# A change to a kernel

A Trainium2 kernel in raw Bass. Each change is traced through the code before it is run; then its result is given, and at the end why.

## The inputs

From the reference program:

~~~python
D_MODEL = 1024
BATCH = 1
SEQ = 256
DEPTH = 2
DEC_BATCH = 8
DEC_SEQ = 4
PAST_LEN = 2048
PAGE_SIZE = 128
MIX = D_MODEL
HEAD_DIM = 64
A_W = MIX // 4
B_W = (3 * MIX) // 8
C_W = MIX - A_W - B_W
A_DK = HEAD_DIM
A_DV = HEAD_DIM
A_HEADS = A_W // A_DV
B_BD = HEAD_DIM
B_BLOCKS = B_W // B_BD
C_DK = HEAD_DIM
C_DV = HEAD_DIM
C_HEADS = C_W // C_DV
LRU_C = 8.0
CONV_W = 4
CHUNK = 64
DN_CONV_CH = 2 * C_HEADS * C_DK + C_W
IN_SPLITS = (A_HEADS * A_DK, A_HEADS * A_DK, A_W, A_W, B_W, B_W,
             C_HEADS * C_DK, C_HEADS * C_DK, C_W, C_W, C_HEADS, C_HEADS)
N_IN = sum(IN_SPLITS)
PEER_HEADS = 8
PEER_DQ = 128
PEER_NKEYS = 128
PEER_TOPK = 16
PEER_N = PEER_NKEYS * PEER_NKEYS
PEER_BLOCK = 256
EPS = 1e-6
kernel_name = 'hymba_hgrn2_rglru_gdn_peer_step'
~~~

The reference program's inputs, by name, type and shape:

~~~text
x_prompt: float32 [1, 256, 1024]
x_sample: float32 [8, 4, 1024]
state_hgrn: float32 [2, 8, 4, 64, 64]
state_lru_h: float32 [2, 8, 384]
state_lru_conv: float32 [2, 8, 3, 384]
state_dn: float32 [2, 8, 6, 64, 64]
state_dn_conv: float32 [2, 8, 3, 1152]
c_prompt: float32 [1, 1024]
c_sample: float32 [8, 1024]
w_ada: float32 [2, 1024, 6144]
b_ada: float32 [2, 6144]
norm1_g: float32 [2, 1024]
norm2_g: float32 [2, 1024]
w_in: float32 [2, 1024, 3340]
lb_param: float32 [2, 256]
a_norm_g: float32 [2, 64]
lru_conv_w: float32 [2, 4, 384]
lru_conv_b: float32 [2, 384]
lru_wa: float32 [2, 6, 64, 64]
lru_ba: float32 [2, 384]
lru_wx: float32 [2, 6, 64, 64]
lru_bx: float32 [2, 384]
lru_L: float32 [2, 384]
dn_conv_w: float32 [2, 4, 1152]
dn_A_log: float32 [2, 6]
dn_dt_bias: float32 [2, 6]
dn_norm_g: float32 [2, 64]
w_out: float32 [2, 1024, 1024]
peer_wq: float32 [2, 1024, 1024]
peer_k1: float32 [2, 128, 64]
peer_k2: float32 [2, 128, 64]
peer_u: float32 [2, 16384, 1024]
peer_v: float32 [2, 16384, 1024]
final_norm_g: float32 [1024]
~~~

## The kernel

This version passes the check below. Parts that the changes do not touch are left out, as marked.

~~~python
from contextlib import ExitStack, contextmanager
import concourse.bass as bass
from concourse import mybir
F32 = mybir.dt.float32
BF16 = mybir.dt.bfloat16
F32R = mybir.dt.float32r
U32 = mybir.dt.uint32
ALU = mybir.AluOpType
ACT = mybir.ActivationFunctionType
AX = mybir.AxisListType.X
ds = bass.ds
P = 128
D = 1024
KD = D // P
DEPTH = 2
NP = 256
NB, NS = 8, 4
NT = NP + NB * NS
EPS = 1e-6
HD = 64
CONV = 4
A_PAIRS, B_TILES, C_PAIRS = 2, 3, 3
C_HEADS = 6
HEADS, NKEYS, TOPK = 8, 128, 16
RING = 3
PARTS = 3
IN_TILES = 26
SECTIONS = (3, 4, 2, 5, 0, 1)
# ... lines 29 to 32 left out
T_IN = 0
T_BETA = T_IN + IN_TILES
T_LOCAL0 = T_BETA + 1
T_GATE = T_LOCAL0 + LOCAL_T[0]
T_LOCAL1 = T_GATE + 1
T_HGRN = T_LOCAL1 + LOCAL_T[1]
T_OUT = T_HGRN + HGRN_T
T_QUERY = T_OUT + KD
# ... lines 41 to 46 stand in the diff
SIGM_Z = [2, 3]
GELU_Z = [11, 12, 13]
# ... lines 49 to 54 left out
SW = NP + NB * SS
SMALL = {}
_at = 0
# ... lines 58 to 64 stand in the diff
SMALL_W = _at
MIXC = {}
_at = 0
for _name, _n in (("block_ones", P), ("levels", 7 * P), ("tri", P), ("tri_s", 32), ("neg", P), ("neg_s", 32),
                  ("batch_cols", NB * 32), ("batch_rows", NB), ("block_rows", P // 8),
                  ("head_sum", 6 * 12), ("head_spread", 6 * P)):
# ... lines 71 to 77 stand in the diff
                  ("p_dc", 9 * 3), ("s_dc", 9 * NB * 3)):
    OUTS[_name] = (_at, _at + _n)
# ... lines 80 to 84 left out
    def __init__(self, eng, sem, base=0):
        self.eng, self.sem, self.base, self.n = eng, sem, base, 0
# ... lines 87 to 90 left out
class Steps:
    def __init__(self, eng, sem):
        self.eng, self.sem, self.n = eng, sem, 0
# ... lines 94 to 97 left out
    def wait(self, n):
        self.eng.wait_ge(self.sem, n)
# ... lines 100 to 102 left out
class Area:
    def __init__(self, tensor, at=0):
        self.tensor, self.at = tensor, at
    def take(self, *shape, dtype=None):
        n = 1
        for s in shape:
            n *= s
        ap = self.tensor[:, self.at:self.at + n]
        self.at += n
        assert self.at <= self.tensor.shape[1]
        if dtype is not None:
            ap = ap.bitcast(dtype)
        names = "abcd"[:len(shape)]
        if len(shape) > 1:
            ap = ap.rearrange(f"p ({' '.join(names)}) -> p {' '.join(names)}", **dict(zip(names, shape)))
        return ap
def spread(ap, axis, n):
    ap = ap.unsqueeze(axis)
    shape = list(ap.shape)
    shape[axis] = n
    return ap.broadcast_to(shape)
def batched(ap):
    return ap.rearrange("p k (b s) -> p k b s", b=NB)
@contextmanager
def signals(nc, names):
    with ExitStack() as ctx:
        sems = {n: ctx.enter_context(nc.semaphore(n)) for n in names.split()}
        yield sems
        for s in sems.values():
            nc.sync.sem_clear(s)
        nc.all_engine_barrier()
class Memory:
    def __init__(self, nc, ctx):
        def sb(name, shape, dtype=F32):
            return ctx.enter_context(nc.sbuf_tensor(name, shape, dtype))
# ... lines 138 to 140 left out
        self.keep = sb("keep", [P, KEEP_W])
        self.small = sb("small", [P, SMALL_W])
        self.mod = sb("mod", [P, 6 * KD, 1 + NB])
        self.gain = sb("gain", [P, 2, KD, 1 + NB])
# ... lines 145 to 159 stand in the diff
        self.zact = a.take(14, NT)
        self.tok = a.take(3, 2 * C_HEADS)
# ... lines 162 to 168 left out
        self.after_local = a.at
        self.xb = a.take(B_TILES, XW)
# ... lines 171 to 178 stand in the diff
        self.best = t.take(2 * HEADS, TOPK)
        self.besti = t.take(2 * HEADS, TOPK, dtype=U32)
        self.bestf = t.take(2 * HEADS, TOPK)
        self.pos = t.take(HEADS * TOPK, dtype=U32)
# ... lines 183 to 188 stand in the diff
        return self.mixc[:, MIXC[name][0]:MIXC[name][1]]
    def out(self, name):
        return self.outs[:, OUTS[name][0]:OUTS[name][1]]
    def tile(self, n):
        return self.ring[:, n % RING, :].rearrange("p (k n) -> p k n", k=KD)
    def wait_tile(self, eng, n):
# ... lines 195 to 202 left out
def load_many(eng, m, stream, l, first, end):
    turns = (end - first) // RING
# ... lines 205 to 210 left out
def scale_shift(steps, m, which, ready):
# ... lines 212 to 214 left out
    at = product(0)
    for k in range(KD):
        hs = m.h[:, k, NP:NT].rearrange("p (b s) -> p b s", b=NB)
        steps.wait(at)
        gained = steps(v.tensor_tensor(hs, hs, spread(m.gain[:, which, k, 1:], 2, NS), ALU.mult))
        v.tensor_scalar(m.h[:, k, 0:NP], m.h[:, k, 0:NP], m.gain[:, which, k, 0:1], m.mod[:, shift + k, 0:1],
                        ALU.mult, ALU.add).then_inc(ready, 1)
        if k + 1 < KD:
            at = product(k + 1)
# ... lines 224 to 236 stand in the diff
    act.activation(m.square[:, k, :], m.x[:, k, :], ACT.Square).then_inc(ready, 1)
def sum_column(pe, m, k, out):
    return pe.matmul(out, m.ones, m.square[:, k, :], start=(k == 0), stop=(k == KD - 1))
def root_of_mean(act, m, sums):
    return act.activation(m.rms[:, :], sums, ACT.Sqrt, bias=m.eps, scale=1.0 / D)
# ... lines 242 to 250 left out
    eng.activation(m.parts[:, q % PARTS, 0, :], half_tile(m, t, half), ACT.Copy).then_inc(s["hi_ready"], 1)
def split_low(eng, m, s, first, g, j, half):
    t, q = first + j, 2 * j + half
    eng.wait_ge(s["hi_ready"], g * 2 * RING + (q + 1))
    eng.tensor_tensor(m.parts[:, q % PARTS, 1, :], half_tile(m, t, half), m.parts[:, q % PARTS, 0, :].bitcast(F32),
                      ALU.subtract).then_inc(m.done[t % RING] if half else s["lo_ready"], 1)
def wait_low(eng, m, s, first, g, j, half):
    t = first + j
    if half:
        eng.wait_ge(m.done[t % RING], g + (t // RING + 1))
    else:
# ... lines 262 to 274 stand in the diff
        for k in range(KD // 2):
            kk = half * KD // 2 + k
# ... lines 277 to 287 stand in the diff
def ada_product(pe, m, k, tile, ps):
    for j in range(4):
        mm = pe.matmul(ps[32 * j:32 * j + 32, 0:2 * P], m.cond[:, k, :], tile[:, 2 * P * j:2 * P * (j + 1)],
                       start=(k == 0), stop=(k == KD - 1))
# ... lines 292 to 294 left out
    for half in range(2):
        out = ps[:, 2 * P + 36 * half:2 * P + 36 * (half + 1)].rearrange("p (j c) -> p j c", j=4)
        mm = pe.matmul(out, rows[:, half * P:(half + 1) * P], corner, start=True, stop=True)
# ... lines 298 to 310 left out
def norm_gain(link, m, which, norm=None):
# ... lines 312 to 314 left out
def setup_block(nc, m, stream, x_in, c_in, keep_in):
    names = ("cond_loaded keep_loaded x_loaded cond_ready step squares_ready sums_ready root_ready rows_ready rows_out "
             "cols_ready cols_out")
    with signals(nc, names) as s, signals(nc, "ada_loaded0 ada_loaded1 ada_loaded2 ada_loaded3") as loaded, \
            nc.psum_tensor("ps_first", [P, 2, 512], F32) as ps, nc.psum_tensor("ps_sum", [P, 512], F32) as ps_sum, \
# ... lines 320 to 322 left out
        rows = Area(m.big, 2 * KD * D).take(2, 2 * P)
        first = KD * SECTIONS.index(0)
# ... lines 325 to 377 left out
def project_block(nc, m, l, hr, stream, small_in, mixc_in, state_in):
    names = ("small_loaded mixc_loaded states_loaded "
             "h_ready step z_out pads_ready hi_ready lo_ready parts_used h_hi h_lo")
    with signals(nc, names) as s, nc.psum_tensor("ps_z", [P, 4, 512], F32) as ps_z, \
            nc.psum_tensor("ps_tok", [P, 512], F32) as tok_ps, nc.Block() as block:
# ... lines 383 to 394 left out
            act.sem_inc(s["parts_used"], PARTS)
# ... lines 396 to 435 left out
        def _(v):
            steps = Steps(v, s["step"])
            def low(k):
                v.wait_ge(s["h_hi"], k + 1)
                v.tensor_tensor(hr[:, 1, k, :], m.h[:, k, :], hr[:, 0, k, :].bitcast(F32), ALU.subtract).then_inc(s["h_lo"], 1)
# ... lines 441 to 450 left out
        @block.tensor
        def _(pe):
# ... lines 453 to 459 stand in the diff
                for k in range(KD):
                    mm = pe.matmul(tok_ps[0:b - a, 12 * t:12 * t + 12], m.h[:, k, a:b], w[:, k, 0:12],
                                   start=(k == 0), stop=(k == KD - 1))
            mm.then_inc(m.done[T_BETA % RING], 1)
def local_block(nc, m, l, stream, ps_mod):
# ... lines 465 to 467 left out
    with signals(nc, names) as s, nc.psum_tensor("ps_q", [P, 6, 512], F32) as ps, nc.Block() as block:
# ... lines 469 to 487 left out
        rows = f.take(2 * P)
# ... lines 489 to 653 left out
def hgrn_block(nc, m, l, stream, ps_mod):
    C = 8
    BLOCKS = NP // C
# ... lines 657 to 661 left out
    with signals(nc, names) as s, nc.psum_tensor("ps_sums", [P, 3, 512], F32) as ps_sums, \
            nc.psum_tensor("ps_outer", [P, 4, 512], F32) as ps_outer, nc.Block() as block:
        f = Area(m.big, m.after_local)
        lb = f.take(A_PAIRS)
# ... lines 666 to 672 stand in the diff
        qt = f.take(A_PAIRS, NT)
# ... lines 674 to 681 left out
        after = f.take(A_PAIRS, BLOCKS, HD)
# ... lines 683 to 849 left out
            link(ve.tensor_scalar(lb, lb, m.par("lb_on"), None, ALU.mult))
# ... lines 851 to 919 left out
def delta_block(nc, m, l):
# ... lines 921 to 925 left out
    with signals(nc, names) as s, nc.psum_tensor("ps_1", [P, 1024], F32) as ps1, \
            nc.psum_tensor("ps_2", [P, 1024], F32) as ps2, nc.psum_tensor("ps_3", [P, 1024], F32) as ps3, \
            nc.psum_tensor("ps_4", [P, 1024], F32) as ps4, nc.Block() as block:
# ... lines 929 to 952 left out
        state = f.take(C_PAIRS, HD)
# ... lines 954 to 1208 left out
def output_block(nc, m, l, hr, stream, small_out, state_out):
# ... lines 1210 to 1213 left out
    HALF = KD // 2
    with signals(nc, names) as s, nc.psum_tensor("ps_w", [P, 8, 512], F32) as ps, nc.Block() as block:
        f = Area(m.big, m.free)
        sq = f.take(5, NT)
        tmp = f.take(KD, NB * NS)
# ... lines 1219 to 1228 left out
        def _(act):
# ... lines 1230 to 1232 left out
            act.activation(norm, ps[0:12, 4, 0:NT], ACT.Sqrt, bias=m.eps[0:12, :], scale=1.0 / HD).then_inc(s["root_ready"], 1)
            for k in range(KD):
                act.wait_ge(s["x_ready"], 2 * k + 2)
                square_column(act, m, k, s["squares2"])
            act.wait_ge(s["sums2"], 1)
# ... lines 1238 to 1244 stand in the diff
                    act.wait_ge(s["query_ready"], i + 1)
                else:
                    m.wait_done(act, T_QUERY + KD - 1)
                act.activation(m.query[:, h, :], ps[:, h, 0:NT], ACT.Copy).then_inc(s["query_out"], 1)
        @block.vector
        def _(v):
# ... lines 1251 to 1253 left out
            def gated(n):
                t = tiles[n]
                gate = m.zact[:, 6 + t, :] if t < 2 else m.zact[:, 11 + t - 5, :]
# ... lines 1257 to 1266 left out
            steps = Steps(v, s["step"])
# ... lines 1268 to 1273 left out
            v.wait_ge(s["x_ready"], 2 * KD)
            v.wait_ge(s["root2"], 1)
            inverse = steps(v.reciprocal(m.rms[:, :], m.rms[:, :]))
            steps.wait(inverse)
            for k in scale_shift(steps, m, 1, s["h_ready"]):
                pass
# ... lines 1280 to 1286 stand in the diff
            def half_product(half, first, end):
                for i in range(first, end):
# ... lines 1289 to 1328 left out
            for k in range(KD):
# ... lines 1330 to 1332 left out
                for i in range(HEADS):
                    h = (i + 1) % HEADS
                    mm = pe.matmul(ps[:, h, 0:NT], m.ring[:, t % RING, h * P:(h + 1) * P], m.h[:, k, :],
                                   start=(k == 0), stop=(k == KD - 1))
                    if k == KD - 1 and i < HEADS - 1:
# ... lines 1338 to 1348 stand in the diff
        def _(sp):
            load_many(sp, m, stream, l, T_U + RING, T_V + RING)
        @block.tensor
# ... lines 1352 to 1369 stand in the diff
            act.sem_inc(s["act_out"], RING)
# ... lines 1371 to 1381 stand in the diff
                gelu(g, j)
                split_high(act, m, s, T_U, g, j + 2, 1)
# ... lines 1384 to 1387 left out
            scores(1)
            tile(0, 0)
# ... lines 1390 to 1398 stand in the diff
        def _(pool):
# ... lines 1400 to 1421 stand in the diff
                link(v.tensor_tensor(c, spread(b[:, 0, :, :], 3, TOPK), spread(b[:, 1, :, :], 2, TOPK), ALU.add))
                score = m.sel[r, 2, tt, :].rearrange("p (h k) -> p h k", h=HEADS)
# ... lines 1424 to 1431 stand in the diff
                    link(v.tensor_copy(m.posf[r, :], m.posp[r, :]))
                    link(v.tensor_tensor(m.hit[r, :, :], spread(m.posf[r, :], 2, TOPK), spread(m.iota[r, 0:TOPK], 1, HEADS * TOPK),
                                         ALU.is_equal))
                    keys = m.bestf[r, side * HEADS:(side + 1) * HEADS, :]
# ... lines 1436 to 1461 stand in the diff
                act.activation(second[:, g, :, :], second[:, g, :, :], ACT.Square).then_inc(s["square_ready"], 1)
                act.wait_ge(s["square_ready"], q)
                act.activation(second[:, g, :, :], second[:, g, :, :], ACT.Relu, bias=m.ones[:, 0:1], scale=-1.0).then_inc(
# ... lines 1465 to 1469 left out
        def _(pe):
            pe.sem_inc(s["gate_ps"], SETS)
            for kind in range(3):
# ... lines 1473 to 1480 stand in the diff
                    pe.wait_ge(s["weighted"], i * SETS + (g + 1))
                    pe.wait_ge(s["second_ready"], i * SETS + (g + 1))
                    for c in range(GROUP):
                        if c % 2 == 0:
                            pe.wait_ge(s["first_ready"], i * (TURN // 2) + (g * GROUP // 2 + c // 2 + 1))
# ... lines 1486 to 1488 left out
        def _(pool):
            pool.wait_ge(s["turned_out"], 3)
            with pool.Fori(0, TURNS) as i:
                for g in range(SETS):
                    pool.wait_ge(s["gate_ps"], i * SETS + (g + 1))
                    pool.tensor_tensor(second[:, g, :, :], spread(m.iota, 1, GROUP),
                                       spread(selT[:, 1, ds(i * TURN + g * GROUP, GROUP)], 2, P),
                                       ALU.subtract).then_inc(s["distance_ready"], 1)
# ... lines 1497 to 1506 stand in the diff
                set_ = g % SETS
                v.wait_ge(s["gate_ps"], i * SETS + (g + 1))
# ... lines 1509 to 1517 left out
                v.tensor_tensor(a, a, ps_g[:, g, :, :].rearrange("p t e -> p e t"), ALU.mult).then_inc(s["weighted"], 1)
# ... lines 1519 to 1523 left out
            for g in range(SETS):
# ... lines 1525 to 1549 stand in the diff
                    hi, lo = part(m, 2 * j + half, 0), part(m, 2 * j + half, 1)
                    pe.wait_ge(s["hi_ready"], g * 2 * RING + (2 * j + half + 1))
                    for side in range(2):
# ... lines 1553 to 1571 stand in the diff
            act.sem_inc(s["parts_used"], PARTS)
            def tile(g, j):
                act.wait_ge(s["parts_used"], g * 2 * RING + (2 * j + PARTS - 2))
# ... lines 1575 to 1595 stand in the diff
            v.memset(zeros[:, :], 0.0).then_inc(s["zeroed"], 1)
# ... lines 1597 to 1607 stand in the diff
    with signals(nc, "y_ready saved") as s, nc.Block() as block:
# ... lines 1609 to 1614 left out
        def _(sp):
            for q in range(4):
                k = slice(2 * q, 2 * q + 2)
# ... lines 1618 to 1624 stand in the diff
        with nc.Fori(0, DEPTH) as l:
            with nc.sbuf_tensor("x_parts", [P, 2, KD, NT], F32R) as hr:
                project_block(nc, m, l, hr, stream, small_in, mixc_in, state_in)
            with nc.psum_tensor("ps_mod", [P, 512], F32) as ps_mod:
# ... lines 1629 to 1639 stand in the diff
        final_block(nc, m, y_out)
def host_layout(a):
# ... lines 1642 to 1646 left out
    stream = np.zeros((DEPTH, TILES, P, D), f)
    for n, section in enumerate(SECTIONS):
        rows = a["w_ada"].reshape(DEPTH, KD, P, 6, D)[:, :, :, section]
# ... lines 1650 to 1653 left out
    gate = stream[:, T_GATE].reshape(DEPTH, P, 8, P)
    for g, name in enumerate(("lru_wa", "lru_wx")):
        for t in range(B_TILES):
            for r in range(2):
                rows = slice(r * HD, (r + 1) * HD)
# ... lines 1659 to 1664 left out
    small = np.zeros((DEPTH, P, SMALL_W), f)
    def put(name, value):
        small[:, :, SMALL[name][0]:SMALL[name][1]] = value
# ... lines 1668 to 1672 left out
    first = np.concatenate([bias[0][:, :2 * KD], feat(a["norm1_g"])[0]], 1)
# ... lines 1674 to 1683 left out
    put("a_log", a["dn_A_log"][:, None, :])
    put("dt_bias", a["dn_dt_bias"][:, None, :])
# ... lines 1686 to 1691 stand in the diff
        put(name, a[key].reshape(DEPTH, NB, CONV - 1, n, P).transpose(0, 4, 3, 1, 2).reshape(DEPTH, P, -1))
    mixc = np.zeros((P, MIXC_W), f)
# ... lines 1694 to 1710 left out
    for n in range(6):
        for r in range(2):
# ... lines 1713 to 1725 stand in the diff
def host_outputs(r):
    import numpy as np
# ... lines 1728 to 1753 left out
~~~

## The check

Each version is built for the chip and then run in the instruction-level simulator with its race detector on. The run must end, and the outputs must be finite and agree with the reference within bounds. A version can fail by a data race, a semaphore race, a deadlock, NaN or inf, wrong values, a read of memory that it has not written, or a refusal by the build. The simulator fills memory that was never written with NaN and refuses most reads of bytes that still belong to an earlier tile. The race detector takes semaphore waits and drains, with what follows from them, as order. Queue order serves between TensorE's matmuls and transposes, except in the row-tile case below; on another engine it does not order a compute instruction's write after an earlier compute instruction's read, whatever the distance. It also counts as data races, when nothing orders them, two engines on one PSUM bank and 32-partition quadrant, reads included; two matmuls from different row tiles of one tiling mode into one bank and quadrant; and two Pool instructions in which different Q7 cores both read or both write the same 16 partitions, the cores being counted from each operand's start partition. A wait on an engine's compute instruction covers its earlier compute instructions. Most reads of SBUF or PSUM bytes last written under another tensor's name are refused, padding included.

## Change 1, to the kernel above

~~~diff
--- before.py
+++ after.py
@@ -41,6 +41,8 @@
 T_U = T_QUERY + KD
 T_V = T_U + NKEYS
 TILES = T_V + NKEYS
+TOPK_TILES = 90
+BIG = 36736
 OUT_K = (2, 3, 4, 0, 1, 5, 6, 7)
 SILU_Z = [0, 1, 6, 7, 23, 24, 25]
 PLAIN_Z = [4, 5, 8, 9, 10, 14, 15, 16, 17, 18, 19, 20, 21, 22]
@@ -58,7 +60,7 @@
 for _name, _n in (("norm1", KD), ("norm2", KD), ("b_ada", 6 * KD), ("lru_w", B_TILES * CONV), ("lru_b", B_TILES),
                   ("dn_w", 9 * CONV), ("ba", B_TILES), ("bx", B_TILES), ("lru_L", B_TILES), ("a_norm", 1),
                   ("dn_norm", 1), ("a_log", C_HEADS), ("dt_bias", C_HEADS), ("final", KD), ("lb", DEPTH * A_PAIRS),
-                  ("lb_on", 1), ("keys", NKEYS), ("lru_h", B_TILES * NB),
+                  ("lb_on", 1), ("keys", NKEYS), ("row_base", 2), ("lru_h", B_TILES * NB),
                   ("lru_conv", B_TILES * NB * (CONV - 1)), ("dn_conv", 9 * NB * (CONV - 1))):
     SMALL[_name] = (_at, _at + _n)
     _at += _n
@@ -71,7 +73,11 @@
     MIXC[_name] = (_at, _at + _n)
     _at += _n
 MIXC_W = _at
-KEEP_W = 3 * P + 1 + 3 * KD
+NSAMP = NB * NS
+FOLD = P // NSAMP
+SLOTS = HEADS * TOPK // FOLD
+KEEP_W = 3 * P + 1 + 3 * KD + NSAMP
+TOPK_GROUPS = ((0, P), (P, P), (NP, NSAMP))
 OUTS = {}
 _at = 0
 for _name, _n in (("p_h", B_TILES), ("s_h", B_TILES * NB), ("p_lc", B_TILES * 3), ("s_lc", B_TILES * NB * 3),
@@ -145,15 +151,17 @@
         self.cond = sb("cond", [P, KD, COND])
         self.rms = sb("rms", [P, NT])
         self.sel = sb("sel", [P, 3, 3, HEADS * TOPK])
-        self.big = sb("big", [P, NKEYS * NT])
-        self.act = self.big[:, :].rearrange("p (e t) -> p e t", t=NT)
+        self.big = sb("big", [P, BIG])
+        self.act = self.big[:, 0:NKEYS * NP].rearrange("p (e t) -> p e t", t=NP)
         self.ident = self.keep[:, 0:P]
         self.ones = self.keep[:, P:2 * P]
         self.iota = self.keep[:, 2 * P:3 * P]
         self.eps = self.keep[:, 3 * P:3 * P + 1]
         self.first_bias = self.keep[:, 3 * P + 1:3 * P + 1 + 2 * KD]
-        self.first_norm = self.keep[:, 3 * P + 1 + 2 * KD:KEEP_W]
+        self.first_norm = self.keep[:, 3 * P + 1 + 2 * KD:3 * P + 1 + 3 * KD]
+        self.folded = self.keep[:, 3 * P + 1 + 3 * KD:KEEP_W]
         self.loaded = [ctx.enter_context(nc.semaphore(f"tile_loaded{i}")) for i in range(RING)]
+        self.fetched = [ctx.enter_context(nc.semaphore(f"row_fetched{i}")) for i in range(2)]
         self.done = [ctx.enter_context(nc.semaphore(f"tile_done{i}")) for i in range(RING)]
         a = Area(self.big)
         self.mixc = a.take(MIXC_W)
@@ -171,8 +179,8 @@
         self.xc = a.take(9, XW)
         self.square = a.take(KD, NT)
         self.free = a.at
-        self.h = Area(self.big, NKEYS * NT - KD * NT).take(KD, NT)
-        t = Area(self.big, 80 * NT)
+        self.h = Area(self.big, BIG - KD * NT).take(KD, NT)
+        t = Area(self.big, TOPK_TILES * NP)
         self.query = t.take(HEADS, NT)
         self.score = t.take(3, 2 * HEADS, NKEYS)
         self.cand = t.take(HEADS, TOPK * TOPK)
@@ -183,6 +191,13 @@
         self.posp = t.take(HEADS * TOPK, dtype=U32)
         self.posf = t.take(HEADS * TOPK)
         self.hit = t.take(HEADS * TOPK, TOPK)
+        t = Area(self.big, NKEYS * NP)
+        self.rows = t.take(2, D)
+        self.tokens = t.take(D)
+        self.u_row = t.take(SLOTS, dtype=U32)
+        self.v_row = t.take(SLOTS, dtype=U32)
+        self.weight = t.take(SLOTS)
+        self.dot = t.take(SLOTS)
     def par(self, name):
         return self.small[:, SMALL[name][0]:SMALL[name][1]]
     def mix(self, name):
@@ -224,13 +239,15 @@
         steps.wait(gained)
         v.tensor_tensor(hs, hs, spread(m.mod[:, shift + k, 1:], 2, NS), ALU.add).then_inc(ready, 1)
         yield k
+def residual_prompt(v, m, which, k, psum, ready):
+    gate = (3 * which + 2) * KD + k
+    v.scalar_tensor_tensor(m.x[:, k, 0:NP], psum, m.mod[:, gate, 0:1], m.x[:, k, 0:NP], ALU.mult, ALU.add).then_inc(ready, 1)
 def residual(steps, m, which, k, psum, tmp, ready):
     v, gate = steps.eng, (3 * which + 2) * KD + k
     t = tmp[:, k, :].rearrange("p (b s) -> p b s", b=NB)
     gated = steps(v.tensor_tensor(t, psum[:, NP:NT].rearrange("p (b s) -> p b s", b=NB),
                                   spread(m.mod[:, gate, 1:], 2, NS), ALU.mult))
-    v.scalar_tensor_tensor(m.x[:, k, 0:NP], psum[:, 0:NP], m.mod[:, gate, 0:1], m.x[:, k, 0:NP],
-                           ALU.mult, ALU.add).then_inc(ready, 1)
+    residual_prompt(v, m, which, k, psum[:, 0:NP], ready)
     steps.wait(gated)
     v.tensor_tensor(m.x[:, k, NP:NT], m.x[:, k, NP:NT], tmp[:, k, :], ALU.add).then_inc(ready, 1)
 def square_column(act, m, k, ready):
@@ -262,13 +279,17 @@
         eng.wait_ge(s["lo_ready"], g * RING + (j + 1))
 def each_tile(eng, first, end, body):
     assert first % RING == 0
-    turns = end // RING
-    with eng.Fori(first // RING, turns) as g:
+    start, turns = first // RING, end // RING
+    if turns - start == 1:
         for j in range(RING):
-            body(g, j)
+            body(start, j)
+    elif turns > start:
+        with eng.Fori(start, turns) as g:
+            for j in range(RING):
+                body(g, j)
     for n in range(turns * RING, end):
         body(turns, n % RING)
-def split_product(pe, m, s, first, g, j, hr, out, columns=None):
+def split_product(pe, m, s, first, g, j, hr, out, tokens, columns=None):
     for half in range(2):
         hi, lo = part(m, 2 * j + half, 0), part(m, 2 * j + half, 1)
         pe.wait_ge(s["hi_ready"], g * 2 * RING + (2 * j + half + 1))
@@ -277,11 +298,11 @@
             if columns is not None:
                 pe.wait_ge(columns, kk + 1)
             for side in range(2):
-                pe.matmul(out, hi[:, k, :], hr[:, side, kk, :], start=(kk + side == 0), stop=False)
+                pe.matmul(out, hi[:, k, :], hr[:, side, kk, 0:tokens], start=(kk + side == 0), stop=False)
         wait_low(pe, m, s, first, g, j, half)
         for k in range(KD // 2):
             kk = half * KD // 2 + k
-            mm = pe.matmul(out, lo[:, k, :], hr[:, 0, kk, :], start=False, stop=(kk == KD - 1))
+            mm = pe.matmul(out, lo[:, k, :], hr[:, 0, kk, 0:tokens], start=False, stop=(kk == KD - 1))
         mm.then_inc(s["parts_used"], 1)
 def ada_index(i):
     return T_LOCAL0 + i if i < LOCAL_T[0] else T_LOCAL1 + i - LOCAL_T[0]
@@ -453,7 +474,7 @@
             for n in range(IN_TILES):
                 if n >= 4:
                     pe.wait_ge(s["z_out"], n - 3)
-                split_product(pe, m, s, T_IN, 0, n, hr, ps_z[:, n % 4, 0:NT], s["h_lo"] if n == 0 else None)
+                split_product(pe, m, s, T_IN, 0, n, hr, ps_z[:, n % 4, 0:NT], NT, s["h_lo"] if n == 0 else None)
             m.wait_tile(pe, T_BETA)
             w = m.tile(T_BETA)
             for t, (a, b) in enumerate(((0, 128), (128, 256), (256, 288))):
@@ -666,7 +687,7 @@
         omlb = f.take(A_PAIRS)
         gate = [None] + [f.take(A_PAIRS, NT) for _ in range(1, C)]
         key = f.take(A_PAIRS, NT)
-        q = f.take(A_PAIRS, NT)
+        q = m.zact[:, 9:11, :]
         start0 = f.take(A_PAIRS, NT)
         start1 = f.take(A_PAIRS, NT)
         since = f.take(A_PAIRS, NT)
@@ -1238,7 +1259,7 @@
             root_of_mean(act, m, ps[:, 0, 0:NT]).then_inc(s["root2"], 1)
             for k in range(KD):
                 act.wait_ge(s["h_ready"], 2 * k + 2)
-                act.activation(hr[:, 0, k, :], m.h[:, k, :], ACT.Copy).then_inc(s["h_hi"], 1)
+                act.activation(hr[:, 0, k, :], m.h[:, k, 0:NP], ACT.Copy).then_inc(s["h_hi"], 1)
             for i in range(HEADS):
                 h = (i + 1) % HEADS
                 if i < HEADS - 1:
@@ -1280,7 +1301,7 @@
             v.wait_ge(s["h_ready"], 2 * KD)
             for k in range(KD):
                 v.wait_ge(s["h_hi"], k + 1)
-                last = steps(v.tensor_tensor(hr[:, 1, k, :], m.h[:, k, :], hr[:, 0, k, :].bitcast(F32), ALU.subtract))
+                last = steps(v.tensor_tensor(hr[:, 1, k, :], m.h[:, k, 0:NP], hr[:, 0, k, :].bitcast(F32), ALU.subtract))
             steps.wait(last)
         @block.tensor
         def _(pe):
@@ -1338,11 +1359,8 @@
                         mm.then_inc(s["query_ready"], 1)
                 mm.then_inc(m.done[t % RING], 1)
 def experts_block(nc, m, l, hr, stream):
-    TT = 96
-    TURNS = NKEYS // RING
-    HALF = TURNS * 5 // 8
-    assert HALF * RING <= 80
-    names = "step score_ps score_out found act_out hi_ready lo_ready parts_used"
+    assert TOPK_TILES % RING == 0
+    names = "step score_ps score_out found act_out hi_ready lo_ready parts_used tokens_ps tokens_out folded"
     with signals(nc, names) as s, nc.psum_tensor("ps_s", [P, 2048], F32) as ps_s, \
             nc.psum_tensor("ps_u", [P, RING, 512], F32) as ps_u, nc.Block() as block:
         @block.sync
@@ -1352,18 +1370,24 @@
         def _(pe):
             def tile(g, j):
                 pe.wait_ge(s["act_out"], g * RING + (j + 1))
-                split_product(pe, m, s, T_U, g, j, hr, ps_u[:, j, 0:NT])
+                split_product(pe, m, s, T_U, g, j, hr, ps_u[:, j, 0:NP], NP)
             assert RING == 3
-            for tt in range(3):
+            for tt, (t0, n) in enumerate(TOPK_GROUPS):
                 if tt:
                     pe.wait_ge(s["score_out"], tt)
                 for h in range(HEADS):
                     for side in range(2):
                         r, c = side * 64, (side * HEADS + h) * NKEYS
-                        mm = pe.matmul(ps_s[0:TT, c:c + NKEYS], m.query[r:r + 64, h, tt * TT:(tt + 1) * TT],
+                        mm = pe.matmul(ps_s[0:n, c:c + NKEYS], m.query[r:r + 64, h, t0:t0 + n],
                                        m.par("keys")[r:r + 64, :], start=True, stop=True)
                 mm.then_inc(s["score_ps"], 1)
                 tile(0, tt)
+            pe.wait_ge(s["score_out"], 3)
+            for k in range(KD):
+                for q in range(FOLD):
+                    mm = pe.matmul(ps_s[q * NSAMP:(q + 1) * NSAMP, k * P:(k + 1) * P], m.h[:, k, NP:NT], m.ident,
+                                   start=True, stop=True)
+            mm.then_inc(s["tokens_ps"], 1)
             each_tile(pe, RING, NKEYS, tile)
         @block.scalar
         def _(act):
@@ -1371,11 +1395,12 @@
             act.sem_inc(s["parts_used"], PARTS)
             def scores(tt):
                 act.wait_ge(s["score_ps"], tt + 1)
-                act.activation(m.score[0:TT, tt, :, :].rearrange("p a b -> p (a b)"), ps_s[0:TT, :], ACT.Copy).then_inc(
+                n = TOPK_GROUPS[tt][1]
+                act.activation(m.score[0:n, tt, :, :].rearrange("p a b -> p (a b)"), ps_s[0:n, :], ACT.Copy).then_inc(
                     s["score_out"], 1)
             def gelu(g, j):
                 act.wait_ge(s["parts_used"], g * 2 * RING + (2 * (j + 1) + PARTS))
-                act.activation(m.act[:, ds(g * RING + j, 1), :].squeeze(1), ps_u[:, j, 0:NT],
+                act.activation(m.act[:, ds(g * RING + j, 1), :].squeeze(1), ps_u[:, j, 0:NP],
                                ACT.Gelu_apprx_tanh).then_inc(s["act_out"], 1)
             def tile(g, j):
                 split_high(act, m, s, T_U, g, j + 2, 0)
@@ -1390,9 +1415,11 @@
             scores(2)
             tile(0, 1)
             tile(0, 2)
-            each_tile(act, RING, HALF * RING, tile)
+            each_tile(act, RING, TOPK_TILES, tile)
             act.wait_ge(s["found"], 3)
-            each_tile(act, HALF * RING, NKEYS - 2, tile)
+            act.wait_ge(s["tokens_ps"], 1)
+            act.activation(m.tokens, ps_s[:, 0:D], ACT.Copy).then_inc(s["tokens_out"], 1)
+            each_tile(act, TOPK_TILES, NKEYS - 2, tile)
             for n in (NKEYS - 2, NKEYS - 1):
                 gelu(n // RING, n % RING)
         @block.gpsimd
@@ -1400,22 +1427,24 @@
             def tile(g, j):
                 for half in range(2):
                     split_low(pool, m, s, T_U, g, j, half)
-            each_tile(pool, 0, NKEYS, tile)
+            def first_half(g, j):
+                split_low(pool, m, s, T_U, g, j, 0)
+            each_tile(pool, 0, TOPK_TILES, tile)
+            each_tile(pool, TOPK_TILES, NKEYS, first_half)
         @block.vector
         def _(v):
             link = Chain(v, s["step"])
-            sides = m.score[0:TT, :, :, :]
-            r = slice(0, TT)
             def top16(values, best, index):
                 link(v.max(best[:, 0:8], values))
                 v.max_index(index[:, 0:8], best[:, 0:8], values)
                 link(v.match_replace(values, best[:, 0:8], values, -3.4e38))
                 link(v.max(best[:, 8:16], values))
                 link(v.max_index(index[:, 8:16], best[:, 8:16], values))
-            for tt in range(3):
+            for tt, (_, rows) in enumerate(TOPK_GROUPS):
+                r = slice(0, rows)
                 v.wait_ge(s["score_out"], tt + 1)
                 for n in range(2 * HEADS):
-                    top16(sides[:, tt, n, :], m.best[r, n, :], m.besti[r, n, :])
+                    top16(m.score[r, tt, n, :], m.best[r, n, :], m.besti[r, n, :])
                 link(v.tensor_copy(m.bestf[r, :, :], m.besti[r, :, :]))
                 b = m.best[r, :, :].rearrange("p (s h) k -> p s h k", s=2)
                 c = m.cand[r, :, :].rearrange("p h (a b) -> p h a b", a=TOPK)
@@ -1424,8 +1453,9 @@
                 pos = m.pos[r, :].rearrange("p (h k) -> p h k", h=HEADS)
                 for h in range(HEADS):
                     top16(m.cand[r, h, :], score[:, h, :], pos[:, h, :])
+                v.wait_ge(s["tokens_ps"], 1)
                 link(v.tensor_tensor(m.posf[r, :].rearrange("p (h k) -> p h k", h=HEADS), score,
-                                     score[:, :, 0:1].broadcast_to([TT, HEADS, TOPK]), ALU.subtract))
+                                     score[:, :, 0:1].broadcast_to([rows, HEADS, TOPK]), ALU.subtract))
                 link(v.tensor_copy(m.sel[r, 2, tt, :], m.posf[r, :]))
                 for side, op, arg in ((0, ALU.logical_shift_right, 4), (1, ALU.bitwise_and, 15)):
                     link(v.tensor_single_scalar(m.posp[r, :], m.pos[r, :], arg, op))
@@ -1436,26 +1466,44 @@
                     hit = m.hit[r, :, :].rearrange("p (h k) a -> p h k a", h=HEADS)
                     link(v.tensor_tensor(hit, hit, spread(keys, 2, TOPK), ALU.mult))
                     link(v.tensor_reduce(m.sel[r, side, tt, :], m.hit[r, :, :], AX, ALU.add))
-                v.sem_inc(s["found"], 1)
+                if tt < 2:
+                    v.sem_inc(s["found"], 1)
+            r = slice(0, NSAMP)
+            first, second = m.sel[r, 0, 2, :], m.sel[r, 1, 2, :]
+            base = m.par("row_base")
+            link(v.scalar_tensor_tensor(m.posf[r, :], first, float(NKEYS), second, ALU.mult, ALU.add))
+            link(v.tensor_scalar(m.posf[r, :], m.posf[r, :], base[r, 0:1], None, ALU.add))
+            for q in range(FOLD):
+                v.tensor_copy(m.u_row[q * NSAMP:(q + 1) * NSAMP, :], m.posf[r, q * SLOTS:(q + 1) * SLOTS]).then_inc(s["folded"], 1)
+            v.wait_ge(s["folded"], FOLD)
+            link(v.scalar_tensor_tensor(m.posf[r, :], second, float(NKEYS), first, ALU.mult, ALU.add))
+            link(v.tensor_scalar(m.posf[r, :], m.posf[r, :], base[r, 1:2], None, ALU.add))
+            for q in range(FOLD):
+                v.tensor_copy(m.v_row[q * NSAMP:(q + 1) * NSAMP, :], m.posf[r, q * SLOTS:(q + 1) * SLOTS]).then_inc(s["folded"], 1)
+            v.wait_ge(s["folded"], 2 * FOLD)
+            v.sem_inc(s["found"], 1)
+            def second_half(g, j):
+                v.wait_ge(s["lo_ready"], g * RING + (j + 1))
+                split_low(v, m, s, T_U, g, j, 1)
+            each_tile(v, TOPK_TILES, NKEYS, second_half)
 def gates_block(nc, m, l):
-    TT = 96
     GROUP = 4
-    TURN = 12
+    TURN = 16
     SETS = TURN // GROUP
-    TURNS = NT // TURN
-    names = "step exp_ready gates_ready turned turned_out first_ready distance_ready square_ready second_ready gate_ps weighted"
-    with signals(nc, names) as s, nc.sbuf_tensor("selT", [P, 3, NT], F32) as selT, \
-            nc.sbuf_tensor("onehot", [P, 2, SETS, GROUP, P], F32) as onehot, nc.psum_tensor("ps_t", [P, 2, 512], F32) as ps_t, \
+    TURNS = NP // TURN
+    names = "step folded exp_ready gates_ready turned turned_out first_ready distance_ready square_ready second_ready gate_ps weighted"
+    with signals(nc, names) as s, nc.sbuf_tensor("selT", [P, 3, NP], F32) as selT, \
+            nc.sbuf_tensor("onehot", [P, SETS, GROUP, P], F32) as second, nc.psum_tensor("ps_t", [P, 2, 512], F32) as ps_t, \
             nc.psum_tensor("ps_g", [P, SETS, GROUP, P], F32) as ps_g, nc.Block() as block:
-        e = m.sel[0:TT, 2, :, :].rearrange("p t (h k) -> p t h k", h=HEADS)
-        total = m.rms[0:TT, 0:3 * HEADS].rearrange("p (t h) -> p t h", h=HEADS)
-        first, second = onehot[:, 0, :, :, :], onehot[:, 1, :, :, :]
+        kinds = ((slice(0, P), slice(0, 2)), (slice(0, NSAMP), slice(2, 3)))
+        first = m.rows.rearrange("p a b -> p (a b)").rearrange("p (s g e) -> p s g e", s=SETS, g=GROUP)
         @block.scalar
         def _(act):
-            act.activation(m.sel[0:TT, 2, :, :], m.sel[0:TT, 2, :, :], ACT.Exp).then_inc(s["exp_ready"], 1)
+            for r, t in kinds:
+                act.activation(m.sel[r, 2, t, :], m.sel[r, 2, t, :], ACT.Exp).then_inc(s["exp_ready"], 1)
             for kind in range(3):
                 act.wait_ge(s["turned"], kind + 1)
-                act.activation(selT[:, kind, :], ps_t[:, kind % 2, 0:NT], ACT.Copy).then_inc(s["turned_out"], 1)
+                act.activation(selT[:, kind, :], ps_t[:, kind % 2, 0:NP], ACT.Copy).then_inc(s["turned_out"], 1)
             def group(i, g):
                 q = i * SETS + (g + 1)
                 act.wait_ge(s["distance_ready"], q)
@@ -1473,8 +1521,8 @@
                 if kind == 2:
                     pe.wait_ge(s["turned_out"], 1)
                     pe.wait_ge(s["gates_ready"], 1)
-                for tt in range(3):
-                    mm = pe.transpose(ps_t[:, kind % 2, tt * TT:(tt + 1) * TT], m.sel[0:TT, kind, tt, :], m.ident[0:TT, 0:TT])
+                for tt in range(2):
+                    mm = pe.transpose(ps_t[:, kind % 2, tt * P:(tt + 1) * P], m.sel[:, kind, tt, :], m.ident)
                 mm.then_inc(s["turned"], 1)
             with pe.Fori(0, TURNS) as i:
                 for g in range(SETS):
@@ -1497,10 +1545,18 @@
         @block.vector
         def _(v):
             link = Chain(v, s["step"])
-            v.wait_ge(s["exp_ready"], 1)
-            link(v.tensor_reduce(total, e, AX, ALU.add))
-            link(v.reciprocal(total, total))
-            v.tensor_tensor(e, e, spread(total, 3, TOPK), ALU.mult).then_inc(s["gates_ready"], 1)
+            for n, (r, t) in enumerate(kinds):
+                e = m.sel[r, 2, t, :].rearrange("p t (h k) -> p t h k", h=HEADS)
+                total = m.rms[r, HEADS * t.start:HEADS * t.stop].rearrange("p (t h) -> p t h", h=HEADS)
+                v.wait_ge(s["exp_ready"], n + 1)
+                link(v.tensor_reduce(total, e, AX, ALU.add))
+                link(v.reciprocal(total, total))
+                v.tensor_tensor(e, e, spread(total, 3, TOPK), ALU.mult).then_inc(s["gates_ready"], 1)
+            v.wait_ge(s["gates_ready"], 2)
+            for q in range(FOLD):
+                v.tensor_copy(m.weight[q * NSAMP:(q + 1) * NSAMP, :],
+                              m.sel[0:NSAMP, 2, 2, q * SLOTS:(q + 1) * SLOTS]).then_inc(s["folded"], 1)
+            v.wait_ge(s["folded"], FOLD)
             v.wait_ge(s["turned_out"], 3)
             v.sem_inc(s["weighted"], SETS)
             def onehots(i, g):
@@ -1525,25 +1581,32 @@
                 if g + 1 < SETS:
                     onehots(TURNS - 1, g + 1)
                 weigh(TURNS - 1, g)
-def combine_block(nc, m, l, stream):
+def combine_block(nc, m, l, stream, u_rows):
     AHEAD = 3
     assert RING % AHEAD == 0 and PARTS == 3
+    TURNS = NKEYS // RING
+    HALF = SLOTS // 2
+    DOT, ADD = 1, 2 + HALF
+    assert ADD + HALF <= TURNS - 3
     names = ("step zeroed summed hi_ready lo_ready parts_used act_hi act_lo x_ready squares_ready sums_ready root_loaded "
-             "root_ready")
-    with signals(nc, names) as s, nc.psum_tensor("ps_y", [P, 8, 512], F32) as ps, \
-            nc.sbuf_tensor("act_parts", [P, AHEAD, 2, NT], F32R) as act_parts, \
-            nc.sbuf_tensor("zeros", [P, NT], BF16) as zeros, \
-            nc.sbuf_tensor("gated", [P, KD, NB * NS], F32) as tmp, nc.Block() as block:
+             "root_ready row_used0 row_used1 dots_ready act_ready weighted samples_ready samples_summed")
+    with signals(nc, names) as s, nc.psum_tensor("ps_y", [P, KD, NP], F32) as ps, \
+            nc.psum_tensor("ps_n", [P, 512], F32) as ps_n, nc.psum_tensor("ps_m", [P, 512], F32) as ps_m, \
+            nc.sbuf_tensor("act_parts", [P, AHEAD, 2, NP], F32R) as act_parts, \
+            nc.sbuf_tensor("zeros", [P, 512], BF16) as zeros, \
+            nc.sbuf_tensor("gated", [P, KD, NSAMP], F32) as tmp, nc.Block() as block:
         def column(g, j):
             return m.act[:, ds(g * RING + j, 1), :].squeeze(1)
+        def pair(k):
+            return ps[:, 2 * k:2 * k + 2, :]
         @block.sync
         def _(sp):
             load_many(sp, m, stream, l, T_V + RING, TILES)
         @block.tensor
         def _(pe):
             pe.wait_ge(s["zeroed"], 1)
-            for k in range(KD):
-                pe.matmul(ps[:, k, 0:NT], zeros[:, 0:P], zeros[:, :], start=True, stop=False)
+            for k in range(KD // 2):
+                pe.matmul(pair(k), zeros[:, 0:P], zeros[:, :], start=True, stop=False)
             def tile(g, j):
                 pe.wait_ge(s["act_hi"], g * RING + (j + 1))
                 for half in range(2):
@@ -1553,19 +1616,25 @@
                         if side and half == 0:
                             pe.wait_ge(s["act_lo"], g * RING + (j + 1))
                         for k in range(KD // 2):
-                            pe.matmul(ps[:, half * KD // 2 + k, 0:NT], hi[:, k, :], act_parts[:, j % AHEAD, side, :],
+                            pe.matmul(ps[:, half * KD // 2 + k, :], hi[:, k, :], act_parts[:, j % AHEAD, side, :],
                                       start=False, stop=False)
                     wait_low(pe, m, s, T_V, g, j, half)
                     for k in range(KD // 2):
-                        mm = pe.matmul(ps[:, half * KD // 2 + k, 0:NT], lo[:, k, :], act_parts[:, j % AHEAD, 0, :],
+                        mm = pe.matmul(ps[:, half * KD // 2 + k, :], lo[:, k, :], act_parts[:, j % AHEAD, 0, :],
                                        start=False, stop=False)
                     mm.then_inc(s["parts_used"], 1)
-            each_tile(pe, 0, NKEYS, tile)
+            each_tile(pe, 0, RING * (TURNS - 2), tile)
+            pe.wait_ge(s["samples_ready"], 1)
             for k in range(KD):
-                pe.matmul(ps[:, k, 0:NT], zeros[:, 0:P], zeros[:, :], start=False, stop=True).then_inc(s["summed"], 1)
+                mm = pe.matmul(ps_m[:, NSAMP * k:NSAMP * (k + 1)], m.tokens[:, k * P:(k + 1) * P], m.folded,
+                               start=True, stop=True)
+            mm.then_inc(s["samples_summed"], 1)
+            each_tile(pe, RING * (TURNS - 2), NKEYS, tile)
+            for k in range(KD // 2):
+                pe.matmul(pair(k), zeros[:, 0:P], zeros[:, :], start=False, stop=True).then_inc(s["summed"], 1)
             for k in range(KD):
                 pe.wait_ge(s["squares_ready"], k + 1)
-                mm = sum_column(pe, m, k, ps[:, 0, 0:NT])
+                mm = sum_column(pe, m, k, ps_n[:, 0:NT])
             mm.then_inc(s["sums_ready"], 1)
         @block.scalar
         def _(act):
@@ -1575,21 +1644,40 @@
                 act.activation(act_parts[:, j % AHEAD, 0, :], column(g, j), ACT.Copy).then_inc(s["act_hi"], 1)
                 for half in range(2):
                     split_high(act, m, s, T_V, g, j, half)
-            each_tile(act, 0, NKEYS, tile)
+            each_tile(act, 0, RING * (DOT + HALF), tile)
+            act.wait_ge(s["dots_ready"], 1)
+            act.activation(m.dot, m.dot, ACT.Gelu_apprx_tanh).then_inc(s["act_ready"], 1)
+            each_tile(act, RING * (DOT + HALF), NKEYS, tile)
             act.activation(m.rms[:, 0:1], m.eps, ACT.Sqrt).then_inc(s["root_loaded"], 1)
             act.wait_ge(s["root_loaded"], 1)
             for k in range(KD):
-                act.wait_ge(s["x_ready"], 2 * k + 2)
+                act.wait_ge(s["x_ready"], k + 2)
                 square_column(act, m, k, s["squares_ready"])
             act.wait_ge(s["sums_ready"], 1)
-            root_of_mean(act, m, ps[:, 0, 0:NT]).then_inc(s["root_ready"], 1)
+            root_of_mean(act, m, ps_n[:, 0:NT]).then_inc(s["root_ready"], 1)
         @block.gpsimd
         def _(pool):
             def tile(g, j):
                 pool.wait_ge(s["act_hi"], g * RING + (j + 1))
                 pool.tensor_tensor(act_parts[:, j % AHEAD, 1, :], column(g, j), act_parts[:, j % AHEAD, 0, :].bitcast(F32),
                                    ALU.subtract).then_inc(s["act_lo"], 1)
-            each_tile(pool, 0, NKEYS, tile)
+            def fetch(table, index, slot):
+                used = slot // 2 if table is u_rows else HALF + slot // 2
+                if used:
+                    pool.wait_ge(s[f"row_used{slot % 2}"], used)
+                pool.indirect_dma_start(m.rows[:, slot % 2, :], None, table,
+                                        bass.IndirectOffsetOnAxis(ap=index[:, slot % SLOTS:slot % SLOTS + 1], axis=0)).then_inc(
+                    m.fetched[slot % 2], 16)
+            v_rows = stream.rearrange("l t p d -> (l t p) d")
+            for turn in range(TURNS):
+                for j in range(RING):
+                    tile(turn, j)
+                    for table, index, at in ((u_rows, m.u_row, DOT), (v_rows, m.v_row, ADD)):
+                        if j == 0 and 0 <= turn - at < HALF:
+                            fetch(table, index, 2 * (turn - at) + 1)
+                        if j == 2 and 0 <= turn + 1 - at < HALF:
+                            fetch(table, index, 2 * (turn + 1 - at))
+            each_tile(pool, RING * TURNS, NKEYS, tile)
         @block.vector
         def _(v):
             steps = Steps(v, s["step"])
@@ -1597,11 +1685,48 @@
             def tile(g, j):
                 for half in range(2):
                     split_low(v, m, s, T_V, g, j, half)
-            each_tile(v, 0, NKEYS, tile)
+            def tile_dot(g, j):
+                tile(g, j)
+                if j:
+                    q = j - 1
+                    v.wait_ge(m.fetched[q], l * (2 * HALF * 16) + (g - (DOT - 1)) * 16)
+                    v.scalar_tensor_tensor(m.rows[:, q, :], m.rows[:, q, :], 1.0, m.tokens, ALU.mult, ALU.mult,
+                                           accum_out=m.dot[:, ds((g - DOT) * 2 + q, 1)]).then_inc(s[f"row_used{q}"], 1)
+            def tile_add(g, j):
+                tile(g, j)
+                if j:
+                    q = j - 1
+                    v.wait_ge(m.fetched[q], l * (2 * HALF * 16) + (g - (ADD - HALF - 1)) * 16)
+                    if q:
+                        v.wait_ge(s["row_used0"], g - (ADD - HALF - 1))
+                    else:
+                        v.wait_ge(s["row_used1"], g - (ADD - HALF))
+                    v.scalar_tensor_tensor(m.tokens, m.rows[:, q, :], m.dot[:, ds((g - ADD) * 2 + q, 1)], m.tokens,
+                                           ALU.mult, ALU.add).then_inc(s[f"row_used{q}"], 1)
+            each_tile(v, 0, RING * DOT, tile)
+            each_tile(v, RING * DOT, RING * (DOT + HALF), tile_dot)
+            for q in range(2):
+                v.wait_ge(s[f"row_used{q}"], HALF)
+            v.sem_inc(s["dots_ready"], 1)
+            v.memset(m.tokens, 0.0).then_inc(s["weighted"], 1)
+            each_tile(v, RING * (DOT + HALF), RING * (DOT + HALF) + RING, tile)
+            v.wait_ge(s["act_ready"], 1)
+            v.tensor_tensor(m.dot, m.dot, m.weight, ALU.mult).then_inc(s["weighted"], 1)
+            v.wait_ge(s["weighted"], 2)
+            each_tile(v, RING * ADD, RING * (ADD + HALF), tile_add)
+            v.wait_ge(s["row_used1"], 2 * HALF)
+            v.sem_inc(s["samples_ready"], 1)
+            each_tile(v, RING * (ADD + HALF), RING * (TURNS - 1), tile)
+            v.wait_ge(s["samples_summed"], 1)
+            gate = 5 * KD
+            gated = steps(v.tensor_tensor(batched(tmp), batched(ps_m[:, 0:KD * NSAMP].rearrange("p (k t) -> p k t", k=KD)),
+                                          spread(m.mod[:, gate:gate + KD, 1:], 3, NS), ALU.mult))
+            steps.wait(gated)
+            v.tensor_tensor(m.x[:, :, NP:NT], m.x[:, :, NP:NT], tmp[:, :, :], ALU.add).then_inc(s["x_ready"], 1)
+            each_tile(v, RING * (TURNS - 1), NKEYS, tile)
             for k in range(KD):
-                v.wait_ge(s["summed"], k + 1)
-                residual(steps, m, 1, k, ps[:, k, :], tmp, s["x_ready"])
-            v.wait_ge(s["x_ready"], 2 * KD)
+                v.wait_ge(s["summed"], k // 2 + 1)
+                residual_prompt(v, m, 1, k, ps[:, k, :], s["x_ready"])
             v.wait_ge(s["root_ready"], 1)
             steps.wait(steps(v.reciprocal(m.rms[:, :], m.rms[:, :])))
 def final_block(nc, m, y_out):
@@ -1618,7 +1743,7 @@
                 sp.wait_ge(s["y_ready"], 2 * q + 2)
                 sp.dma_start(y_out[:, k, :], m.h[:, k, :]).then_inc(s["saved"], 16)
             sp.wait_ge(s["saved"], 64)
-def build(nc, stream, small_in, mixc_in, keep_in, state_in, x_in, c_in, y_out, small_out, state_out):
+def build(nc, stream, u_rows, small_in, mixc_in, keep_in, state_in, x_in, c_in, y_out, small_out, state_out):
     with ExitStack() as ctx:
         m = Memory(nc, ctx)
         setup_block(nc, m, stream, x_in, c_in, keep_in)
@@ -1629,11 +1754,11 @@
                 local_block(nc, m, l, stream, ps_mod)
                 hgrn_block(nc, m, l, stream, ps_mod)
             delta_block(nc, m, l)
-            with nc.sbuf_tensor("h_parts", [P, 2, KD, NT], F32R) as hr:
+            with nc.sbuf_tensor("h_parts", [P, 2, KD, NP], F32R) as hr:
                 output_block(nc, m, l, hr, stream, small_out, state_out)
                 experts_block(nc, m, l, hr, stream)
             gates_block(nc, m, l)
-            combine_block(nc, m, l, stream)
+            combine_block(nc, m, l, stream, u_rows)
             for sem in m.loaded + m.done:
                 nc.sync.sem_clear(sem)
             nc.all_engine_barrier()
@@ -1686,6 +1811,8 @@
     put("final", a["final_norm_g"].reshape(KD, P).T[None])
     put("lb", np.concatenate([a["lb_param"][n].reshape(A_PAIRS, P).T for n in range(DEPTH)], 1)[None])
     put("lb_on", (np.arange(DEPTH) > 0).astype(f)[:, None, None])
+    layer = np.arange(DEPTH)
+    put("row_base", np.stack([layer * NKEYS * NKEYS, (layer * TILES + T_V) * P], 1)[:, None, :])
     put("keys", np.concatenate([a["peer_k1"], a["peer_k2"]], 2).transpose(0, 2, 1))
     put("lru_h", a["state_lru_h"].reshape(DEPTH, NB, B_TILES, P).transpose(0, 3, 2, 1).reshape(DEPTH, P, -1))
     for name, key, n in (("lru_conv", "state_lru_conv", B_TILES), ("dn_conv", "state_dn_conv", 9)):
@@ -1713,13 +1840,14 @@
             heads_of[r * HD:(r + 1) * HD, n, 2 * n + r] = 1
     const("head_sum", heads_of.reshape(P, -1))
     const("head_spread", heads_of.transpose(2, 1, 0).reshape(12, -1))
-    keep = np.concatenate([np.eye(P), np.ones((P, P)), np.tile(np.arange(P), (P, 1)), np.full((P, 1), EPS), first], 1).astype(f)
+    keep = np.concatenate([np.eye(P), np.ones((P, P)), np.tile(np.arange(P), (P, 1)), np.full((P, 1), EPS), first,
+                           np.tile(np.eye(NSAMP), (FOLD, 1))], 1).astype(f)
     def heads(v, n):
         return v.reshape(DEPTH, NB, n, 2, HD, HD).transpose(0, 3, 4, 2, 1, 5).reshape(DEPTH, P, -1)
     state = np.concatenate([heads(a["state_hgrn"], A_PAIRS), heads(a["state_dn"], C_PAIRS)], 2)
     x = np.concatenate([a["x_prompt"].reshape(NP, D), a["x_sample"].reshape(NB * NS, D)], 0)
     c = np.concatenate([a["c_prompt"], a["c_sample"], np.zeros((COND - 1 - NB, D), f)], 0)
-    return {"stream": stream, "small": small, "mixc": mixc, "keep": keep, "state": np.ascontiguousarray(state),
+    return {"stream": stream, "u_rows": a["peer_u"].reshape(-1, D), "small": small, "mixc": mixc, "keep": keep, "state": np.ascontiguousarray(state),
             "x": np.ascontiguousarray(x.reshape(NT, KD, P).transpose(2, 1, 0)),
             "c": np.ascontiguousarray(c.reshape(COND, KD, P).transpose(2, 1, 0))}
 OUTPUTS = {"y": (P, KD, NT), "small_out": (DEPTH, P, OUTS_W), "state_out": (DEPTH, P, STATE_W)}
~~~

### Trace

1. Hunks in order.
- Constants: `TOPK_TILES = 90`, `BIG = 36736`.
- SMALL gains `row_base` (2). KEEP gains 32 columns. FOLD=4, SLOTS=32, groups (0,128), (128,128), (256,32).
- Memory: `big` shrinks and `act` gets a 256 stride. `h`, the top-k area, `rows`, `tokens`, `u_row`, `v_row`, `weight`, `dot` are placed; `fetched` semaphores are new.
- `residual_prompt`; `each_tile` with static single turns; `split_product` takes `tokens`.
- hgrn: `q` moves onto `m.zact[:, 9:11, :]`.
- output: `hr` holds 256 columns.
- experts: new groups, tokens transposed into `ps_s`, VectorE takes second halves, row indices folded.
- gates: TURN 16, `first` in `m.rows`, weights folded.
- combine: gathered rows, dots, adds, `ps_n`, `ps_m`.
- build and host: `u_rows`, `row_base`, the stacked identity.

2. Layout of `big`. Act ends at 128*256 = 32768. Rows are 32768..34816, tokens 34816..35840, u_row to 35872, v_row to 35904, weight to 35936, dot to 35968. `h` starts at 36736-2304 = 34432. The top-k area starts at 90*256 = 23040, the same as the old 80*288. Query ends at 25344, score 31488, cand 33536, best 33792, besti 34048, bestf 34304, pos 34432, posp 34560, posf 34688, hit 36736. It fits exactly, but posp, posf, hit, tokens and the index columns lie over `h`.

3. Can VectorE overwrite `h` before TensorE reads its sample columns? The first overlapping write is posf, behind `v.wait_ge(s["tokens_ps"], 1)`. The increment sits on the last of 32 transposing matmuls, and matmuls complete in program order. ScalarE writes tokens only after `found` 3 and `tokens_ps` 1. By then hit is finished, since VectorE waits `folded` 8 before the last `found`. The overlap is closed.

4. Can this wait deadlock? `tokens_ps` needs `score_out` 3; ScalarE runs `scores(2)` before `tile(0, 1)`, and the third score group precedes TensorE's tile(0,2). No VectorE work is needed there, since Pool makes lows up to tile 89. ScalarE's look-ahead at tile 89 splits 90 and 91. Slot reuse for 91's second half needs TensorE to finish 90's first half, whose low Pool makes. Then ScalarE waits `found` 3, which VectorE reaches alone. Progress holds.

5. Who releases ring tiles from 90? VectorE waits `lo_ready` for g*3+j+1, so Pool has read its half, then increments `m.done`. At g=30, j=0 the value is 91; Pool's increments for earlier tiles precede that one. The tail is (42,0),(42,1). No competing increments.

6. PSUM in experts. The transposes write partitions 0, 32, 64, 96 of columns 0..1023 after `score_out` 3. All contract over 128 rows, so there are no differing row tiles. Score sides 0 and 64 keep to banks 0-1 and 2-3. The ScalarE read of 1024 columns follows completion.

7. Indices. `first*128+second+l*16384` addresses `peer_u.reshape(-1, D)`. The second is `second*128+first+(l*TILES+T_V)*128`, i.e. tile second, partition first. The host lines filling the V tiles are left out; this matches the tile/partition use only if they put the second key on the tile. Values remain far below 2^24. The four copies to partitions 32q cover all 128 rows, and posf is rewritten only after `folded` 4.

8. Gates. `first` needs 4*4*128 = 2048 columns, exactly rows. `ps_g` is 4 banks and `ps_t` 2. Exp reads sel rows 0..127 for t 0,1 and rows 0..31 for t 2, all written. TensorE's `gates_ready` 1 can only be the prompt part. Turns 16*16 = 256. The weight copy follows `gates_ready` 2. Indices at 35840 and up are untouched.

9. Combine PSUM. `ps_y` is 8*256 fp32 = 4 banks, two k per bank. One 512-wide zero matmul with start opens each bank, and all later ones use start=False, so no partial sum is lost. `ps_n` and `ps_m` add 2 banks. In `ps_m` each start clears only bits, and each column group is one matmul, so the data stays.

10. Fetch loop, HALF=16, DOT=1, ADD=18. Turn 0, j=2: u slot 0, no wait. Turn 1, j=0: slot 1; j=2: slot 2 needs `row_used0` 1, given at VectorE g=1, j=1. Turn 16, j=0: slot 31 needs `row_used1` 15. Turn 17, j=2: v slot 0 needs `row_used0` 16, given at g=16. Turn 33, j=0: last v slot 31. VectorE at g=1 waits 16, at g=16 waits 256, at g=18 waits 272, at g=33 waits 512; in layer 1 the offset is 512. `fetched` is never cleared, but the offset matches 32 fetches per semaphore. Only one fetch per semaphore is in flight, because the next waits `row_used`; so the Trainium skill's warning on two DMAs sharing one semaphore (DMA: Bandwidth & Descriptors) does not bite.

11. Does Pool's blocking on a row stall the tiles? For slot 3 at turn 2 it waits for VectorE's g=1, j=2, after tile 5's halves. TensorE needs act lows up to 5, already issued by Pool. Later turns have the same lag.

12. Token accumulation. At g=18, q=0 waits `row_used1` 16; q=1 waits `row_used0` 17. At g=33: 31 and 32. Each read-after-write of tokens is thus ordered by semaphore, one of the cures that the VectorE page of the Trainium skill names. The memset follows both `row_used` at 16; the dot product with weight follows `act_ready`; the first add follows `weighted` 2. All 32 dot columns are written on 128 partitions.

13. ScalarE waits `dots_ready` after tile 50; VectorE's g=16 needs only tiles to 50. VectorE's g=17 needs 51..53, issued after the Gelu. TensorE waits `samples_ready` after 120 tiles; VectorE raised it after 102. VectorE waits `samples_summed` after 123, which needs TensorE through 120 only. No cycle.

14. Residual. The stacked identity sums the four fold groups. `spread(m.mod[:, 40:48, 1:], 3, NS)` is [P,8,8,4], matching `batched(tmp)`, and `tensor_tensor` has one PSUM input. x_ready: 1 for samples plus k+1 prompts, so `k + 2` is right. VectorE reads bank k//2 after its stop matmul.

15. hgrn's `q`. Slots 9 and 10 of zact must be dead. The gated lines use 6,7 for t<2 and 11..13 for C, so 8..10 plausibly hold the B gates, used in the local block, which precedes. The lines are left out; nothing printed after hgrn reads 9 or 10. The shape is equal.

16. Space: big loses 512 bytes while keep and small gain 136; none of the block tensors in SBUF grows except zeros, which grows by 448 bytes beside an act_parts that shrinks by 768. No space trouble.

17. No printed line yields a fault. The riskiest new access is the posf/hit/index writes over `h`, closed by `v.wait_ge(s["tokens_ps"], 1)`; next is the reuse of zact 9..10, whose readers are not printed. The forecast is a pass.

Verdict before the run: it passes the check (chance of passing: 79 in 100).

### Result

The version passed the check. It also gave the right result on a Trainium2 chip.

## Why change 1 passed

A near version failed with a semaphore race:

~~~text
SemaphoreRace: Pool (I-8023) drains, which waits for semaphore $107 fetched0 to reach 1024, the software DGE's count for the DMAs it queued on it, but the semaphore is at 512 after being decremented or cleared without a dma_reset: on hardware Pool is still waiting (dma_reset the semaphore before clearing it).
~~~

From that version to this one:

~~~diff
--- before.py
+++ after.py
@@ -162,4 +162,5 @@
         self.folded = self.keep[:, 3 * P + 1 + 3 * KD:KEEP_W]
         self.loaded = [ctx.enter_context(nc.semaphore(f"tile_loaded{i}")) for i in range(RING)]
+        self.fetched = [ctx.enter_context(nc.semaphore(f"row_fetched{i}")) for i in range(2)]
         self.done = [ctx.enter_context(nc.semaphore(f"tile_done{i}")) for i in range(RING)]
         a = Area(self.big)
@@ -1589,5 +1590,5 @@
     assert ADD + HALF <= TURNS - 3
     names = ("step zeroed summed hi_ready lo_ready parts_used act_hi act_lo x_ready squares_ready sums_ready root_loaded "
-             "root_ready fetched0 fetched1 row_used0 row_used1 dots_ready act_ready weighted samples_ready samples_summed")
+             "root_ready row_used0 row_used1 dots_ready act_ready weighted samples_ready samples_summed")
     with signals(nc, names) as s, nc.psum_tensor("ps_y", [P, KD, NP], F32) as ps, \
             nc.psum_tensor("ps_n", [P, 512], F32) as ps_n, nc.psum_tensor("ps_m", [P, 512], F32) as ps_m, \
@@ -1667,5 +1668,5 @@
                 pool.indirect_dma_start(m.rows[:, slot % 2, :], None, table,
                                         bass.IndirectOffsetOnAxis(ap=index[:, slot % SLOTS:slot % SLOTS + 1], axis=0)).then_inc(
-                    s[f"fetched{slot % 2}"], 16)
+                    m.fetched[slot % 2], 16)
             v_rows = stream.rearrange("l t p d -> (l t p) d")
             for turn in range(TURNS):
@@ -1689,5 +1690,5 @@
                 if j:
                     q = j - 1
-                    v.wait_ge(s[f"fetched{q}"], (g - (DOT - 1)) * 16)
+                    v.wait_ge(m.fetched[q], l * (2 * HALF * 16) + (g - (DOT - 1)) * 16)
                     v.scalar_tensor_tensor(m.rows[:, q, :], m.rows[:, q, :], 1.0, m.tokens, ALU.mult, ALU.mult,
                                            accum_out=m.dot[:, ds((g - DOT) * 2 + q, 1)]).then_inc(s[f"row_used{q}"], 1)
@@ -1696,5 +1697,5 @@
                 if j:
                     q = j - 1
-                    v.wait_ge(s[f"fetched{q}"], (g - (ADD - HALF - 1)) * 16)
+                    v.wait_ge(m.fetched[q], l * (2 * HALF * 16) + (g - (ADD - HALF - 1)) * 16)
                     if q:
                         v.wait_ge(s["row_used0"], g - (ADD - HALF - 1))
~~~

The delicate place is the life of the two fetch semaphores over the layers. In `combine_block` each gets 32 gathers of 16, so 512 per layer and 1024 after two.

The near version named `fetched0 fetched1` in `names`, so `signals` ran `nc.sync.sem_clear(s)` on them when the block ended. The message gives the rule: the software DGE's count for the DMAs it queued outlives a plain clear. Pool's drain waited for 1024 while the semaphore stood at 512. The numbers fit the second layer's 512 on top of a cleared first layer.

This version allocates `self.fetched` in `Memory`, increments `m.fetched[slot % 2]`, and leaves it out of `for sem in m.loaded + m.done:`. The value therefore keeps pace with the DGE's count. The waits must then be absolute: `l * (2 * HALF * 16) + (g - (DOT - 1)) * 16` gives 16 to 256 in layer 0 and 528 to 768 in layer 1. The add waits give 272 to 512 and 784 to 1024. Without the `l` term, layer 1's waits would already be met by layer 0's total (not run).

The trace in hindsight. The forecast was right. Step 10 decided it: no clear, offset 512, final waits 512 and then 1024. It treated the missing clear only as something the offset must match, and did not see that a clear itself would break Pool's drain.

Step 4 is false in "ScalarE's look-ahead at tile 89 splits 90 and 91": `j + 2` makes it split tile 91 alone; tile 90 is split at tile 88. The progress argument survives.

Step 7's table order and step 15's "plausibly hold the B gates" rested on left-out lines. The correct outputs in the simulator and on the chip settle that the row indices and the moved `q` serve these inputs.

To carry over. When gathers issued from Pool go into a loop over layers, check whether their completion semaphore is cleared between trips without a `dma_reset`; if it is left uncleared instead, check that every wait carries the earlier trips' total.
